# A change to a kernel

A Trainium2 kernel in raw Bass. Each change is traced through the code before it is run; then its result is given, and at the end why.

## The inputs

From the reference program:

~~~python
D_MODEL = 1024
BATCH = 1
SEQ = 256
DEPTH = 1
MIX_WIDTH = D_MODEL
HEAD_DIM = 64
ATTN_WIDTH = MIX_WIDTH // 2
N_Q_HEADS = ATTN_WIDTH // HEAD_DIM
N_KV_HEADS = 2
KV_GROUP = N_Q_HEADS // N_KV_HEADS
KV_WIDTH = N_KV_HEADS * HEAD_DIM
WINDOW = 128
ATTN_BLOCK = 128
LRU_WIDTH = MIX_WIDTH - ATTN_WIDTH
LRU_BLOCKS = 8
LRU_BLOCK_W = LRU_WIDTH // LRU_BLOCKS
CONV_WIDTH = 4
LRU_C = 8.0
IN_SPLITS = [ATTN_WIDTH, ATTN_WIDTH + KV_WIDTH, ATTN_WIDTH + 2 * KV_WIDTH, ATTN_WIDTH + 2 * KV_WIDTH + LRU_WIDTH]
IN_COLS = ATTN_WIDTH + 2 * KV_WIDTH + 2 * LRU_WIDTH
N_EXPERTS = 32
TOP_K = 4
D_EXPERT = D_MODEL
SWIGLU_LIMIT = 7.0
SWIGLU_ALPHA = 1.702
MOE_BLOCK = 256
EPS = 1e-6
DEPTH_2 = 2
GRID_W = 64
ROPE_THETA = 10000.0
Q_BLOCK = 128
MLA_HEADS = 8
MLA_Q_LORA = 256
MLA_KV_LORA = 128
MLA_NOPE = 64
MLA_ROPE = 32
MLA_V = 64
MLA_QK = MLA_NOPE + MLA_ROPE
GQA_HEADS = 8
GQA_KV_HEADS = 2
GQA_HEAD_DIM = 64
POOL_WINDOWS = (2, 4, 8, 16)
POOL_GROUPS = 4
POOL_GROUP = 128
CONV_W = 3
def setup_inputs(seed=0):
    out = dict(first_inputs(seed))
    for name, value in second_inputs(seed + 1).items():
        if name != "x":
            out[name + "_2"] = value
    return out
def setup_inputs(seed=0):
    import zlib
    import numpy as np
    out = dict(_drawn_inputs(seed))
    spreads = {}
    factors = {'b_rg_a': 8.0,
     'b_rg_x': 8.0,
     'sinks': 8.0,
     'b_router': 3.63,
     'b_gu': 6.686,
     'b_down': 8.0,
     'mla_q_norm_g_2': 6.686,
     'mla_q_head_g_2': 7.095,
     'mla_k_head_g_2': 6.75,
     'gqa_q_head_g_2': 8.0,
     'gqa_k_head_g_2': 8.0,
     'ffn_conv_b_2': 5.591}
    for name, (base, spread) in spreads.items():
        noise = np.random.default_rng([zlib.crc32(name.encode()), seed]).standard_normal(out[name].shape)
        drawn = base * np.exp(spread * noise) if base else spread * noise
        out[name] = __import__('jax').numpy.asarray(drawn.astype(out[name].dtype))
    for name, factor in factors.items():
        out[name] = (out[name] * factor).astype(out[name].dtype)
    return out
~~~

## The kernel

This version passes the check below. Parts that the changes do not touch are left out, as marked.

~~~python
from contextlib import ExitStack
import numpy as np
import concourse.bass as bass
from concourse import mybir
F32 = mybir.dt.float32
F32R = mybir.dt.float32r
I32 = mybir.dt.int32
U32 = mybir.dt.uint32
ALU = mybir.AluOpType
ACT = mybir.ActivationFunctionType
AX = mybir.AxisListType
P = 128
T = 256
TT = T // P
D = 1024
DT = D // P
EPS = 1e-6
HD = 64
NH = 8
NE = 32
# ... lines 21 to 28 left out
FEW = 64
FEWER = 32
LIMIT, ALPHA = 7.0, 1.702
RING = 24576
LRING = 10240
MRING = 16384
NI, NG, NB, NW = 4, 16, 6, 26
BR = (2, 1, 0)
FIRST = ("w_gq1", "w_po0", "w_gkv", "w_po1")
HEAP = 21600
# ... lines 39 to 45 stand in the diff
CLASSES = ((64, 1), (96, 2), (160, 3), (256, 4))
class Signal:
    def __init__(self, sem, per=0):
        self.sem, self.per = sem, per
    def at(self, count, run=None):
        return count if run is None else run * self.per + count
# ... lines 52 to 67 left out
        self.drain, self.prior, last = [], [], {}
# ... lines 69 to 83 left out
        self.at, self.over = {}, {}
# ... lines 85 to 157 left out
    at, off = {}, 0
    for k, v in parts.items():
        at[k] = (off, v.shape[1])
        off += v.shape[1]
    return np.concatenate(list(parts.values()), 1).astype(np.float32), at
VEC1 = {"b_ada": 48, "c": 8, "g_mix": 8, "conv_w": 16, "conv_b": 4, "b_rg_a": 4, "b_rg_x": 4, "lam": 4,
        "g_attn": 4, "g_lru": 4, "g_ffn": 8, "g_final": 8, "sinks": 8, "b_router": 32, "b_gu": NE * 16}
# ... lines 165 to 167 left out
    at, off = {}, 0
    for k, n in table.items():
        at[k] = (off, n)
        off += n
    return at, off
def build(nc, dram, out, stop=None):
    ctx = ExitStack()
    CAT = dram["const_at"]
    V1, V1N = columns(VEC1)
    V2, V2N = columns(VEC2)
    CN = dram["consts"].shape[1]
    def sb(name, shape, dt=F32):
        return ctx.enter_context(nc.sbuf_tensor(name, shape, dt))
    def signal(name, per=0):
        return Signal(ctx.enter_context(nc.semaphore(name)), per)
    with ctx:
        xT = sb("xT", [P, DT, T])
        consts = sb("consts_sb", [P, CN])
        vec1 = sb("vec1", [P, V1N])
        vec2_all = sb("vec2_all", [P, NL, V2N])
        vec2 = sb("vec2", [P, V2N])
        counts_i = sb("counts_i", [1, NE + 1], I32)
        with nc.sbuf_tensor("ring", [P, RING], F32) as ring, nc.sbuf_tensor("heap", [P, HEAP], F32) as heap:
            pass
        sb("layer_ring", [P, LRING])
# ... lines 193 to 199 stand in the diff
        def const(name, n=None):
            o, w = CAT[name]
            return consts[:, o:o + (n or w)]
        def v1(name, i=None):
# ... lines 204 to 208 left out
        class Carve:
            def __init__(self, spare=False):
                self.areas = [[heap, 0, HEAP]] + ([[ring, LRING + 2 * DT * T + 4 * UNIT, RING]] if spare else [])
            def __call__(self, *shape):
                n = int(np.prod(shape))
                for a in self.areas:
                    if a[1] + n <= a[2]:
                        ap = a[0][:, a[1]:a[1] + n]
                        a[1] += n
                        break
                else:
                    raise ValueError(f"no room for {shape}")
                if len(shape) == 2:
                    return ap.rearrange("p (a b) -> p a b", a=shape[0])
                if len(shape) == 3:
                    return ap.rearrange("p (a b c) -> p a b c", a=shape[0], b=shape[1])
                return ap
# ... lines 226 to 228 left out
        mix_cols = {"w_xr": 512, "w_xg": 512, "w_kv": 384, "w_q": 512, "wo_l": D, "wo_a": D}
# ... lines 230 to 235 left out
        EXPERT = [(f"gu{q}", 4 * D) for q in range(GU)] + [(f"dn{j}", 2 * D) for j in range(4)]
        exp_stream = Stream(EXPERT, RING)
# ... lines 238 to 243 left out
        lay_stream = Stream(layer, LRING, again=True)
        LAY_LAST = {"w_lat": "ckv", "w_gq0": "gq0", "w_gkv": "gk",
                    "w_uq": "uq3", "w_ukv": "uv1", "pool_w": "pl1", "up0": "up1"}
        def piece(stream, name, a, b=None):
            o = stream.at[name]
            ap = ring[:, o:o + stream.size[name]]
            return ap.rearrange("p (k n) -> p k n", k=a) if b is None else \
                ap.rearrange("p (k g n) -> p k g n", k=a, g=b)
# ... lines 252 to 255 left out
        exp_in = {n: signal(f"in_{n}", 16) for n, _ in EXPERT}
# ... lines 257 to 260 left out
        bias_sent, bias_in = signal("bias_sent"), signal("bias_in")
        bias_rows = nc.dram_tensor("bias_rows", (NE, 2 * D), F32, kind="Internal").ap()
        take = Carve()
        hT = take(DT, T)
        sq = take(DT, T)
# ... lines 266 to 300 stand in the diff
            + [("kd", "act"), ("v", "act"), ("q0", "act")] + [(f"s{h}", "dve") for h in range(4)] \
            + [("ssl", "dve"), ("q1", "act")] + [(f"s{h}", "dve") for h in range(4, NH)]
        MIXFILLS = Fills(first + [("pt0", "act", 0), ("pt1", "act", 1), ("o0", "act", 2), ("pt2", "act", 0), ("pt3", "act", 1),
                                  ("ad1", "act", 3), ("o1", "act", 2), ("pt4", "act", 0), ("pt5", "act", 1), ("at1", "dve", 3),
# ... lines 305 to 325 left out
        chosen_ready, gate_ready, slots_ready = signal("chosen_ready"), signal("gate_ready"), signal("slots_ready")
        h2T = hT
        htok = sq.rearrange("p a b -> p (a b)").rearrange("p (a b) -> p a b", a=TT)
        take_e = Carve()
# ... lines 330 to 347 stand in the diff
                                    router[:, :, 128:161])
        gate_of = router[:, :, 96:129]
# ... lines 350 to 355 stand in the diff
        up_full, up_taken = signal("up_full", R), signal("up_taken", R)
        g_ready, sig_ready, hid_ready = signal("g_ready", 2 * R), signal("sig_ready", 2 * R), signal("hid_ready", 2 * R)
        hidT_full, hidT_ready = signal("hidT_full", 2 * R), signal("hidT_ready", 2 * R)
        sg_full, sg_ready = signal("sg_full", R), signal("sg_ready", R)
        y_full, y_ready = signal("y_full", R), signal("y_ready", R)
        combined = signal("combined", R)
        pick_ready, pickg_ready = signal("pick_ready", 1), signal("pickg_ready", 1)
        bias_split, bias_ready, sel_ready = signal("bias_split"), signal("bias_ready"), signal("sel_ready", 1)
# ... lines 364 to 368 left out
        take = Carve(spare=True)
        L = {}
        tail = Carve()
        tail.areas[0][1] = HEAP - 3 * DT * T - 64
        assert tail.areas[0][1] >= SPLIT - (RING - LRING)
        take.areas[0][2] = tail.areas[0][1]
        L["sq"], L["rs"], L["mk"] = tail(NH, T), tail(NH, T), tail(NH, T)
        L["stat"], L["rq"] = tail(3, 8), tail(2, 2 * NH)
        xgain = L["mk"]
        xg2_end = SPLIT - (RING - LRING)
        xgain2 = heap[:, xg2_end - DT * T:xg2_end].rearrange("p (a b) -> p a b", a=DT)
# ... lines 380 to 383 left out
        L["cq"], L["ckv"], L["krope"] = take(2, T), take(T), take(T)
        L["gq"], L["gk"], L["gv"] = take(4, T), take(2, T), take(TT, P)
        L["pool"] = take(4, T + 2 * PAD)
        L["sumA"], L["sumB"] = take(T + 2 * PAD), take(T + 2 * PAD)
        L["mq"], L["mv"] = take(NH, T), take(TT, 512)
        L["gates"] = take(24, T)
        turned_at = [take(4, T) for _ in range(3)][0:2]
# ... lines 391 to 394 left out
        L["pT"] = L["sq"].rearrange("p a b -> p (a b)").rearrange("p (a b) -> p a b", a=4)
# ... lines 396 to 433 left out
        S = {name: signal(f"l_{name}", per) for name, per in {
            "vecs": 1, "sq1": 4, "var1": 1, "std1": 2, "xg": 2 * DT, "h1": 7, "lsq": 1, "lvar": 1, "lstd": 1, "lat": 1,
            "gsq": 1, "gvar": 1, "gstd": 1, "gn": 1, "rope_g": 1, "qvar": 1, "qstd": 1,
            "ksq": 1, "kvar": 2, "kstd": 1, "kn": 1, "rope_m": 3, "krope": 1, "mixed": 1,
            "nmax": 2 * NH, "fold": 2, "pnorm": 2 * NH, "merged": 4, "sq2": 4, "var2": 1, "std2": 1,
            "h2": 2, "vals": FT, "conv": FT, "silu": FT, "ffact": FT,
# ... lines 440 to 483 left out
        def by_count(eng, e, expert):
            n = eng.value_load(counts_i[0:1, bass.ds(e, 1)], min_val=0, max_val=T)
            def among(classes):
# ... lines 487 to 490 left out
                with eng.If(n <= most):
# ... lines 492 to 497 left out
        def _(sp):
            def last_of(name):
                sp.wait_ge(mix_full.sem, MIXFILLS.full(name))
            w_in = dram["w_in"].rearrange("(k p) n -> p k n", p=P)
            w_ada = dram["w_ada"].rearrange("(k p) n -> p k n", p=P)
            w_out = dram["w_out"].rearrange("(k p) n -> p k n", p=P)
            def load_ada(r, c):
                sp.dma_start(ada(r, c), w_ada[:, c, ADA * r:ADA * (r + 1)]).then_inc(ada_in[c].sem, 16)
            sp.dma_start(vec1[:, :], dram["vec1"]).then_inc(vec1_in.sem, 16)
            sp.dma_start(consts[:, 0:2 * P], dram["consts"][:, 0:2 * P]).then_inc(vec1_in.sem, 16)
            sp.dma_start(xT[:, :, :], dram["xT"].rearrange("(k p) t -> p k t", p=P)).then_inc(x_in.sem, 16)
# ... lines 509 to 512 left out
            for g, w in enumerate(("w_rg_a", "w_rg_x")):
                sp.dma_start(w_rg[:, 4 * g:4 * g + 4, :],
                             dram[w].rearrange("(t b) i j -> (b i) t j", b=2)).then_inc(rg_in.sem, 16)
# ... lines 516 to 524 left out
            sp.dma_start(consts[:, 2 * P:], dram["consts"][:, 2 * P:]).then_inc(late_in.sem, 16)
# ... lines 526 to 528 left out
            last_of("ad0")
            for name, k in (("wo_l", 4), ("wo_a", 0)):
                sp.dma_start(mix_piece(name), w_out[:, k:k + 4, :]).then_inc(mix_in[name].sem, 16)
            sp.dma_start(w_route, dram["w_router"].rearrange("(k p) n -> p k n", p=P)).then_inc(route_in.sem, 16)
            sp.dma_start(vec2_all[:, :, :], dram["vec2"]).then_inc(route_in.sem, 16)
            sp.dma_start(b_down, dram["b_down"]).then_inc(route_in.sem, 16)
            for c in range(DT):
                last_of("xr1" if c < 2 else "xg1" if c < 4 else "v" if c == 4 else "q1")
                load_ada(1, c)
            for c in range(DT):
                if c < DT - 1:
                    sp.wait_ge(ada_used.sem, DT - 1 + c + 1)
                else:
                    last_of("ad1")
                load_ada(2, c)
            sp.wait_ge(bias_sent.sem, 16)
            sp.wait_ge(merged_ready.sem, 1)
# ... lines 546 to 554 stand in the diff
                    if name.startswith("gu"):
                        sp.dma_start(piece(exp_stream, name, 1)[:, 0, :], gu[:, j, :]).then_inc(exp_in[name].sem, 16)
                    else:
                        sp.dma_start(piece(exp_stream, name, 1)[:, 0, :], dn[:, j // 2, j % 2, :]).then_inc(exp_in[name].sem, 16)
            def after_mixer(name):
                lo = exp_stream.at[name]
                return mix_full.sem, MIXFILLS.full("mo3" if mix_at["wo_l"] <= lo < MRING else "ad2")
# ... lines 562 to 575 stand in the diff
                sp.wait_ge(out_stored.sem, 16)
                return
            lay_names = [n for n, _ in layer]
            def load_layer(l, names, before):
                w_in2 = dram["w_in_2"][l].rearrange("(k p) n -> p k n", p=P)
                w_out2 = dram["w_out_2"][l].rearrange("(k p) n -> p k n", p=P)
                w_up = dram["ffn_w_up_2"][l].rearrange("(k p) (g n) -> p k g n", p=P, g=2)
                w_down = dram["ffn_w_down_2"][l].rearrange("(k p) n -> p k n", p=P)
                for name in names:
# ... lines 585 to 590 left out
                    elif before is None:
                        j = (lay_stream.at[name] + w - 1) // exp_stream.size["gu0"]
                        if j < GU - 1:
                            sp.wait_ge(gu_used.sem, gu_used.at(j + 1, NE - 1))
                        else:
                            sp.wait_ge(up_full.sem, up_full.at(R, NE - 1))
# ... lines 597 to 602 left out
                    if name == "w_lat":
                        sp.dma_start(piece(lay_stream, name, 8), w_in2[:, :, 0:416]).then_inc(here, 16)
                    elif name.startswith("w_gq"):
                        c = 416 + 256 * int(name[4])
                        sp.dma_start(piece(lay_stream, name, 8), w_in2[:, :, c:c + 256]).then_inc(here, 16)
                    elif name == "w_gkv":
                        dst = piece(lay_stream, name, 8)
# ... lines 610 to 615 left out
                    elif name.startswith("w_po"):
                        c = 1184 + 256 * int(name[4])
                        sp.dma_start(piece(lay_stream, name, 8), w_in2[:, :, c:c + 256]).then_inc(here, 16)
                    elif name == "w_uq":
                        sp.dma_start(piece(lay_stream, name, 2), dram["mla_w_uq_2"][l].rearrange("(k p) n -> p k n", p=P)) \
                          .then_inc(here, 16)
                    elif name == "w_ukv":
                        o = lay_stream.at[name]
                        sp.dma_start(ring[:, o:o + 1024], dram["mla_w_ukv_2"][l]).then_inc(here, 16)
                    elif name == "pool_w":
                        sp.dma_start(piece(lay_stream, name, 4), dram["pool_w_2"][l].rearrange("g c d -> c g d")) \
                          .then_inc(here, 16)
                    elif name.startswith("ga"):
                        n = int(name[2:])
                        c = 1696 + (n % 3) * D + 256 * (n // 3)
                        sp.dma_start(piece(lay_stream, name, 8), w_in2[:, :, c:c + 256]).then_inc(here, 16)
                    elif name.startswith("br"):
                        w_br = dram[("w_branch_mla_2", "w_branch_gqa_2", "w_branch_pool_2")[int(name[2])]][l]
                        c = 512 * int(name[3])
                        sp.dma_start(piece(lay_stream, name, 4), w_br.rearrange("(k p) n -> p k n", p=P)[:, :, c:c + 512]) \
                          .then_inc(here, 16)
                    elif name.startswith("wo"):
                        j = int(name[2])
                        sp.dma_start(piece(lay_stream, name, 8), w_out2[:, :, 256 * j:256 * (j + 1)]).then_inc(here, 16)
# ... lines 640 to 644 left out
                    elif name.startswith("down"):
                        j, c = int(name[4]), int(name[5])
                        sp.dma_start(piece(lay_stream, name, min(DN_K, FT - DN_K * c)),
                                     w_down[:, DN_K * c:min(DN_K * (c + 1), FT), 256 * j:256 * (j + 1)]).then_inc(here, 16)
# ... lines 649 to 656 left out
            for i in range(4):
                sp.wait_ge(lay_drained["dve"].sem, lay_drained["dve"].at(LF.drain[LF.index[f"dn{i}"]][1], NL - 1))
# ... lines 659 to 662 left out
        def _(pe):
# ... lines 664 to 822 left out
            for k in range(DT):
                pe.wait_ge(h_ready.sem, DT + k + 1)
                last = mm(b[0:NE, 0:T], w_route[:, k, :], h2T[:, k, :], start=k == 0, stop=k == DT - 1)
# ... lines 826 to 835 left out
            for t in range(TT):
                last = nc.tensor.transpose(b[:, NE * t:NE * (t + 1)], logits[:, P * t:P * (t + 1)], ident[0:NE, 0:NE])
# ... lines 838 to 843 left out
            mm(b[:, 0:NE], const("earlier"), chosen[:, 0, :], start=True, stop=True)
            mm(b[:, NE:2 * NE], const("ones"), chosen[:, 0, :], start=True, stop=False)
            mm(b[:, NE:2 * NE], const("earlier"), chosen[:, 1, :], start=False, stop=True)
# ... lines 847 to 849 left out
            both = (slice(0, FEW), slice(FEW, P))
            quarter = [slice(FEWER * j, FEWER * (j + 1)) for j in range(4)]
            def acc_of(f, c):
                return psum[4 + 2 * f + c // 2][:, T * (c % 2):T * (c % 2) + T]
            def gather(r, bank=2):
                for t in range(TT):
                    for f in range(2):
                        last = mm(psum[bank][both[f], :], pick[:, t, FEW * r:FEW * (r + 1)],
                                  htok[:, t, 512 * f:512 * (f + 1)], start=t == 0, stop=t == TT - 1)
                return last
            def turn_gathered(bank=0):
                for c in range(4):
                    last = nc.tensor.transpose(psum[bank][:, P * c:P * (c + 1)], x_tok[:, T * (c // 2) + c % 2:T * (c // 2 + 1):2], ident)
# ... lines 863 to 869 left out
            def turn_gates(r, o):
                for t in range(TT):
# ... lines 872 to 877 left out
            def gu_piece(k):
                return piece(exp_stream, f"gu{k // 2}", 2)[:, k % 2, :].rearrange("p (g f n) -> p g f n", g=2, f=2)
            def gu_input(x, k):
                return x[:, 2 * (k // 2 % 2) + k % 2, k // 4, :]
# ... lines 882 to 887 stand in the diff
            def biases():
                for g in range(2):
                    mm(psum[g], bias_sel.rearrange("p a b -> p (a b)"), bias_pair[:, g, :], start=True, stop=False,
                       skip_group_check=True)
# ... lines 892 to 899 left out
            def down_step(k, bank, x, o, n):
                wt = piece(exp_stream, f"dn{k // 2}", 2)[:, k % 2, :]
                for f in range(2):
                    last = mm(psum[bank][FEW * f:FEW * f + n, :], x[:, o:o + n], wt[:, 512 * f:512 * (f + 1)],
                              start=k == 0, stop=k == DT - 1)
                return last
            def down_at(k):
                c, f, b = k // 4, k // 2 % 2, k % 2
                return T * c + P * b + FEW * f
            def single(e, r, at, u, final):
# ... lines 910 to 919 left out
                last.then_inc(up_full.sem, u)
                pe.wait_ge(y_ready.sem, y_ready.at(R + at, e))
                pe.wait_ge(sg_ready.sem, sg_ready.at(R + at, e))
                combine(y_sb, sgT).then_inc(combined.sem, u)
# ... lines 924 to 930 left out
                for h in range(2):
# ... lines 932 to 934 left out
                    turn_hidden(3 if h == 0 else 1, hid[:, T * h:T * (h + 1)]).then_inc(hidT_full.sem, u)
                pe.wait_ge(g_ready.sem, g_ready.at(2 * (at + u), e))
                pe.wait_ge(x_ready.sem, x_ready.at(R + at + u, e))
                turn_gathered().then_inc(xT_full.sem, u)
                for k in range(DT):
# ... lines 940 to 946 stand in the diff
                last.then_inc(y_full.sem, u)
            def biases_few():
                for g in range(2):
                    for f in range(2):
                        for c in range(2):
                            mm(psum[2][quarter[2 * f + c], T * g:T * (g + 1)], bias_sel[:, f, 0:FEWER].bitcast(F32),
                               bias_pair.bitcast(F32)[:, g, T * c:T * (c + 1)],
                               start=g == 0, stop=False, skip_group_check=True)
            def gu_few(k, gate_done=None):
                wt = gu_piece(k)
                for g in range(2):
                    for f in range(2):
                        for c in range(2):
                            last = mm(psum[2][quarter[2 * f + c], T * g:T * (g + 1)], gu_input(xgC, k),
# ... lines 961 to 964 left out
            def few_at(k):
                c, f, b = k // 4, k // 2 % 2, k % 2
                return P * b + FEW * f + FEWER * c
            def double(e, r, at, u):
# ... lines 969 to 996 left out
                wide(DT - 1).then_inc(up_full.sem, u)
                few((DT - 2, DT - 1)).then_inc(up_full.sem, u)
                pe.wait_ge(sg_ready.sem, sg_ready.at(R + at, e))
                combine(y_sb, sgT).then_inc(combined.sem, u)
# ... lines 1001 to 1008 left out
                for h in range(2):
# ... lines 1010 to 1012 left out
                    turn_hidden(3 if h == 0 else 1, hid[:, T * h:T * (h + 1)]).then_inc(hidT_full.sem, u)
                pe.wait_ge(up_taken.sem, up_taken.at(to + u, e))
                pe.wait_ge(hid_ready.sem, hid_ready.at(2 * (to + u), e))
                turn_hidden(2, hid_c).then_inc(hidT_full.sem, 2 * u)
                pe.wait_ge(x_ready.sem, x_ready.at(R + at + 2 * u, e))
                turn_gathered().then_inc(xT_full.sem, u)
# ... lines 1019 to 1025 stand in the diff
                        last.then_inc(y_full.sem, u)
                    for k in (2 * j, 2 * j + 1):
                        last = down_step(k, 2, hidT, down_at(k), FEW)
                    last.then_inc(*((dn_used.sem, 1) if j < 3 else (y_full.sem, u)))
                pe.wait_ge(y_ready.sem, y_ready.at(R + to, e))
                combine(y_c, sgC).then_inc(combined.sem, u)
# ... lines 1032 to 1042 left out
            for t in range(TT):
                last = nc.tensor.transpose(b[0:NE, P * t:P * (t + 1)], gate[:, t, :], ident)
# ... lines 1045 to 1050 left out
            for d in range(DT):
                mm(acc[d], b_down[:, P * d:P * (d + 1)], gateT[0:NE, :], start=d % 2 == 0, stop=False,
# ... lines 1053 to 1055 left out
            with pe.Fori(0, NE) as e:
                by_count(pe, e, expert)
            pe.wait_ge(y_ready.sem, y_ready.at(R, NE))
            combine(y_sb, sgT).then_inc(combined.sem, R)
            pe.wait_ge(xT_ready.sem, xT_ready.at(R, NE))
# ... lines 1061 to 1337 left out
        def _(act):
# ... lines 1339 to 1352 left out
            f(small[:, 4:8], small[:, 0:4], ACT.Exp, scale=-1.0).then_inc(lam_exp.sem, 1)
# ... lines 1354 to 1359 left out
            for i in range(2):
                out_of(f"xr{i}", xr[:, 2 * i:2 * i + 2, 3:3 + T])
                drained(f"xr{i}")
# ... lines 1363 to 1387 left out
            f(lru_t, lru_t, ACT.Sqrt).then_inc(sqrt_ready.sem, 1)
# ... lines 1389 to 1393 left out
            f(sq_lru, lru_a, ACT.Square).then_inc(sqm_ready.sem, 1)
# ... lines 1395 to 1406 left out
            def turned(h):
                b = full(f"pt{h}")
                f(pT[:, h % 2, :], b[:, 0:384], ACT.Copy).then_inc(mix_drained["act"].sem, 1)
# ... lines 1410 to 1420 left out
            f(sq_attn, attnT, ACT.Square).then_inc(sqm_ready.sem, 1)
# ... lines 1422 to 1425 left out
            f(bias_pair[:, :, :], bias_raw, ACT.Copy).then_inc(bias_split.sem, 1)
            if stop == "mix":
                return
            for i in range(4):
                dve_drained(f"mo{i}")
                f(sq_x1[:, 2 * i:2 * i + 2, :], xT[:, 2 * i:2 * i + 2, :], ACT.Square).then_inc(sqm_ready.sem, 1)
# ... lines 1432 to 1436 left out
            out_of("lt", logits, lambda b: b[0:NE, 0:T])
# ... lines 1438 to 1440 left out
            for t in range(TT):
                ins = f(gexp[:, t, :], lg[:, t, :], ACT.Exp, bias=ntop[:, t, :])
            ins.then_inc(gate_exp.sem, 1)
            def gathered(at, e, bank):
                act.wait_ge(x_full.sem, x_full.at(at, e))
                return f(x_tok, psum[bank], ACT.Copy)
            def gated(at, u, e):
                for h in range(2):
                    act.wait_ge(g_ready.sem, g_ready.at(2 * at + (h + 1) * u, e))
                    f(act_s[:, T * h:T * (h + 1)], act_g[:, T * h:T * (h + 1)], ACT.Sigmoid, scale=ALPHA) \
                        .then_inc(sig_ready.sem, u)
            def next_input(at, u, e):
                act.wait_ge(xT_full.sem, xT_full.at(at, e))
                f(xgT.rearrange("p a b c -> p (a b c)"), psum[0], ACT.Copy).then_inc(xT_ready.sem, u)
            def single(e, at, u):
# ... lines 1456 to 1458 left out
                f(sgT, psum[3][:, 0:T], ACT.Copy).then_inc(sg_ready.sem, u)
                gathered(R + at + u, e, 2).then_inc(x_ready.sem, u)
                next_input(R + at + u, u, e)
                act.wait_ge(y_full.sem, y_full.at(at + u, e))
                f(y_sb, psum[2], ACT.Copy).then_inc(y_ready.sem, u)
            def double(e, at, u):
# ... lines 1465 to 1467 left out
                f(xgC.rearrange("p a b c -> p (a b) c"), psum[3].rearrange("p (q s) -> p q s", s=FEW)[:, :, 0:FEWER], ACT.Copy) \
# ... lines 1469 to 1471 left out
                f(act_sc, act_gc, ACT.Sigmoid, scale=ALPHA).then_inc(sig_ready.sem, 2 * u)
                act.wait_ge(combined.sem, combined.at(to, e))
                act.wait_ge(sg_full.sem, sg_full.at(to + u, e))
                f(sg_both, psum[3], ACT.Copy).then_inc(sg_ready.sem, 2 * u)
                gathered(R + to + u, e, 0).then_inc(x_ready.sem, u)
                next_input(R + to + u, u, e)
                act.wait_ge(y_full.sem, y_full.at(to, e))
                f(y_c, psum[3], ACT.Copy).then_inc(y_ready.sem, u)
                act.wait_ge(y_full.sem, y_full.at(to + u, e))
                f(y_sb, psum[2], ACT.Copy).then_inc(y_ready.sem, u)
# ... lines 1482 to 1488 left out
            f(x_tok, psum[2], ACT.Copy).then_inc(x_ready.sem, R)
            b = full("gT")
            f(gateT[0:NE, :], b[0:NE, 0:T], ACT.Copy).then_inc(mix_drained["act"].sem, 1)
# ... lines 1492 to 1499 stand in the diff
                f(L["sq"][:, 2 * i, :], hT[:, 2 * i, :], ACT.Square, scale=v1("g_final", 2 * i))
                f(L["sq"][:, 2 * i + 1, :], hT[:, 2 * i + 1, :], ACT.Square, scale=v1("g_final", 2 * i + 1)) \
                    .then_inc(S["sq1"].sem, 1)
            act.wait_ge(var_ready.sem, 5)
            for l in range(NL):
# ... lines 1505 to 1509 left out
                def out_of(name, dst, src=None, func=ACT.Copy, **kw):
# ... lines 1511 to 1517 left out
                def lead(n):
                    name, src, hi, _ = early_unit(n)
                    act.wait_ge(*lay_in.here(name, l))
                    f(hi, src, ACT.Copy).then_inc(S["whi"].sem, 1)
# ... lines 1522 to 1537 left out
                for i in range(2):
                    f(h_hi[:, 4 * i:4 * i + 4, :], L["h"][:, 4 * i:4 * i + 4, :], ACT.Copy).then_inc(S["hhi"].sem, 1)
# ... lines 1540 to 1618 left out
                def leading(n):
# ... lines 1620 to 1622 left out
                    f(hi, src, ACT.Copy).then_inc(S["whi"].sem, 1)
# ... lines 1624 to 1626 left out
                for i in range(2):
                    ready("hfull", i + 1)
                    f(h_hi[:, 4 * i:4 * i + 4, :], h_full[:, 4 * i:4 * i + 4, :], ACT.Copy).then_inc(S["hhi"].sem, 1)
                leading(3)
                ready("h2", 2)
                for ft in range(FT + 2):
# ... lines 1633 to 1649 left out
                    if ft >= 2:
                        ready("ffact", ft - 1)
                        f(f_hi[:, ft - 2, :], ff_t[:, (ft - 2) % 4, :], ACT.Copy).then_inc(S["fhi"].sem, 1)
# ... lines 1653 to 1662 left out
        def _(dve):
# ... lines 1664 to 1680 left out
            v.tensor_tensor(small[:, 0:4], small[:, 0:4], v1("lam"), ALU.max).then_inc(lam_exp_in.sem, 1)
            o = V1["b_rg_a"][0]
            v.tensor_scalar(small[:, 24:32], vec1[:, o:o + 8], 0.5, None, ALU.mult).then_inc(decay_ready.sem, 1)
# ... lines 1684 to 1696 left out
            v.tensor_scalar(decay, p4, 2.0, None, ALU.mult).then_inc(decay_ready.sem, 1)
            v.tensor_scalar(decay2, p4, -4.0, None, ALU.mult).then_inc(decay_ready.sem, 1)
# ... lines 1699 to 1730 left out
            v.tensor_tensor(gel, gel, xg, ALU.mult).then_inc(gel_poly.sem, 1)
# ... lines 1732 to 1738 left out
            v.tensor_scalar(lru_a, lru_a, -1.0, 1.0, ALU.mult, ALU.add).then_inc(a_ready.sem, 1)
# ... lines 1740 to 1750 left out
            def masked(half):
# ... lines 1752 to 1762 left out
                v.tensor_tensor(stat[:, 3, :, hs], sinks, stat[:, 0, :, hs], ALU.subtract).then_inc(negmax_ready.sem, 1)
            def normalized(half):
# ... lines 1765 to 1770 left out
                v.tensor_tensor(probs[:, hs, P:3 * P], probs[:, hs, P:3 * P],
                                stat[:, 5, 1, hs].unsqueeze(2).to_broadcast([P, 4, T]), ALU.mult).then_inc(probs_ready.sem, 1)
# ... lines 1773 to 1844 left out
            v.tensor_scalar(slot[:, :, 0:NE], slot[:, :, 0:NE], -1.0, None, ALU.add).then_inc(slots_ready.sem, 1)
# ... lines 1846 to 1866 left out
            v.tensor_tensor(gate, gexp, gsum[:, :, 1:2].to_broadcast([P, TT, NE]), ALU.mult).then_inc(gate_ready.sem, 1)
            v.memset(y_sb, 0.0).then_inc(y_ready.sem, R)
# ... lines 1869 to 1872 left out
            v.tensor_copy(router[:, 0, 60:61], gsum[:, 0, 0:1]).then_inc(slots_ready.sem, 1)
            def gate_part(h, u):
                part = slice(T * h, T * (h + 1))
                v.tensor_scalar(act_g[:, part], psum[0][:, part], LIMIT, None, ALU.min).then_inc(g_ready.sem, u)
            def up_part(h, at, u, e):
                part = slice(T * h, T * (h + 1))
                ins = v.tensor_scalar(act_u[:, part], psum[1][:, part], LIMIT, -LIMIT, ALU.min, ALU.max)
# ... lines 1880 to 1884 left out
                v.scalar_tensor_tensor(out=act_u[:, part], in0=act_u[:, part], scalar=1.0, in1=act_g[:, part],
# ... lines 1886 to 1888 left out
                v.tensor_tensor(hid[:, part], act_u[:, part], act_s[:, part], ALU.mult).then_inc(hid_ready.sem, u)
            def hidden_part(h, at, u, e):
                dve.wait_ge(hidT_full.sem, hidT_full.at(2 * at + (h + 1) * u, e))
                v.tensor_copy(hidT[:, T * h:T * (h + 1)], psum[3 if h == 0 else 1][:, 0:T]).then_inc(hidT_ready.sem, u)
            def wide_hidden(at, u, e):
# ... lines 1894 to 1897 left out
                dve.wait_ge(up_full.sem, up_full.at(at + u, e))
# ... lines 1899 to 1907 left out
            def double(e, at, u):
# ... lines 1909 to 1912 left out
                dve.wait_ge(up_full.sem, up_full.at(to + u, e))
                v.tensor_scalar(act_gc, psum[2][:, 0:T], LIMIT, None, ALU.min).then_inc(g_ready.sem, 2 * u)
                v.tensor_scalar(act_uc, psum[2][:, T:2 * T], LIMIT, -LIMIT, ALU.min, ALU.max).then_inc(up_taken.sem, u)
                dve.wait_ge(g_ready.sem, g_ready.at(2 * (to + u), e))
                dve.wait_ge(up_taken.sem, up_taken.at(to + u, e))
                v.scalar_tensor_tensor(out=act_uc, in0=act_uc, scalar=1.0, in1=act_gc, op0=ALU.add, op1=ALU.mult) \
# ... lines 1919 to 1921 left out
                v.tensor_tensor(hid_c, act_uc, act_sc, ALU.mult).then_inc(hid_ready.sem, 2 * u)
# ... lines 1923 to 1925 left out
                v.tensor_copy(hidT_c, psum[2][:, 0:T]).then_inc(hidT_ready.sem, 2 * u)
            def expert(e, rounds):
# ... lines 1928 to 1930 left out
                    else:
                        single(e, at, u, at + u == R)
                dve.wait_ge(sg_full.sem, sg_full.at(R, e))
# ... lines 1934 to 1941 stand in the diff
            c.mark(v.tensor_copy(gains[:, 0:NL, :], vec2_all[:, :, V2["attn_norm"][0]:V2["attn_norm"][0] + DT]))
            c.step(v.memset(gains[:, NL, :], 0.0))
            c.step(v.tensor_tensor(gain0, gains[:, 0, :], v1("g_final"), ALU.mult))
            for k in range(DT + 1):
                if k < DT:
                    v.scalar_tensor_tensor(out=hT[:, k, :], in0=psum[4 + k // 2][:, T * (k % 2):T * (k % 2) + T],
                                           scalar=modT[:, 40 + k:41 + k], in1=xT[:, k, :], op0=ALU.mult, op1=ALU.add) \
                        .then_inc(x2_ready.sem, 1)
                if k >= 1:
                    dve.wait_ge(x2_ready.sem, k)
                    v.tensor_scalar(xgain[:, k - 1, :], hT[:, k - 1, :], gain0[:, k - 1:k], None, ALU.mult) \
                        .then_inc(S["xg"].sem, 1)
            dve.wait_ge(fin_full.sem, 1)
            c.step(v.tensor_scalar(c2, psum[3][:, 0:T], 1.0 / D, EPS, ALU.mult, ALU.add))
            v.reciprocal(c2, c2).then_inc(var_ready.sem, 1)
            dve.wait_ge(var_ready.sem, 5)
            for l in range(NL):
# ... lines 1959 to 1984 left out
                taken(v.scalar_tensor_tensor(out=r1, in0=full("ss1")[:, 0:T], scalar=1.0 / D, in1=c2, op0=ALU.mult,
# ... lines 1986 to 2155 left out
                for i in range(4):
# ... lines 2157 to 2159 left out
                    for k in (2 * i, 2 * i + 1):
                        v.tensor_scalar(xgain2[:, k, :], xT[:, k, :], v2("ffn_norm", k), None, ALU.mult).then_inc(S["xg"].sem, 1)
# ... lines 2162 to 2181 left out
                for ft in range(FT + 2):
# ... lines 2183 to 2210 left out
                    if ft < FT:
# ... lines 2212 to 2215 left out
                        v.tensor_copy(L["stat"][:, 0, 0:1], L["stat"][:, 0, 1:2]).then_inc(S["conv"].sem, 1)
# ... lines 2217 to 2220 left out
                def added(i):
# ... lines 2222 to 2224 left out
                    for k in (2 * i, 2 * i + 1):
                        g = gains[:, bass.ds(l + 1, 1), k:k + 1].rearrange("p a b -> p (a b)")
                        v.tensor_scalar(xgain[:, k, :], xT[:, k, :], g, None, ALU.mult).then_inc(S["xg"].sem, 1)
# ... lines 2228 to 2235 left out
        def _(pool):
            g = nc.gpsimd
            g.memset(xr[:, :, 0:3], 0.0).then_inc(zeroed.sem, 1)
# ... lines 2239 to 2286 left out
def kernel(**inputs):
# ... lines 2288 to 2327 left out
    arrays, dram = {}, {"const_at": const_at}
    for name, a in sent.items():
        arrays[f"in_{name}"] = np.ascontiguousarray(a)
        dram[name] = nc.dram_tensor(f"in_{name}", a.shape, F32, kind="ExternalInput").ap()
# ... lines 2332 to 2335 left out
~~~

## The check

Each version is built for the chip and then run in the instruction-level simulator with its race detector on. The run must end, and the outputs must be finite and agree with the reference within bounds. A version can fail by a data race, a semaphore race, a deadlock, NaN or inf, wrong values, a read of memory that it has not written, or a refusal by the build. The simulator fills memory that was never written with NaN and refuses most reads of bytes that still belong to an earlier tile.

## Change 1, to the kernel above

~~~diff
--- before.py
+++ after.py
@@ -39,7 +39,9 @@
 UNIT = 2048
 DN_K = UNIT // T
 GU = 4
+STAGE = HEAP - TT * 320 - 4 * UNIT
 SPLIT = 2 * DT * T + 4 * UNIT + 2 * FT * T
+BIAS = STAGE - 2 * 512 - 2 * FEW
 STOP = None
 LCH = {"dve": 125, "pool": 23}
 ROUNDS = 4
@@ -193,7 +195,7 @@
         h_hi, h_lo = sb("h_hi", [P, DT, T], F32R), sb("h_lo", [P, DT, T], F32R)
         w_hi, w_lo = sb("w_hi", [P, 2, UNIT], F32R), sb("w_lo", [P, 2, UNIT], F32R)
         f_hi, f_lo = sb("f_hi", [P, FT, T], F32R), sb("f_lo", [P, FT, T], F32R)
-        sb("between", [P, 16384 - LRING])
+        sb("between", [P, RING + BIAS - LRING - SPLIT])
         bias_pair = sb("bias_pair", [P, 2, 512], F32R)
         bias_sel = sb("bias_sel", [P, 2, FEW], F32R)
         psum = [ctx.enter_context(nc.psum_tensor(f"bank{b}", [P, 512], F32))[:, :] for b in range(8)]
@@ -266,35 +268,37 @@
         rstd = take(2, T)
         modT = take(48)
         scale1, scale2 = take(8), take(8)
+        vtok = take(TT, P)
+        decay, decay2 = take(4), take(4)
+        small_done = take(1)
+        mod_rows = take(512)
+        w_rg = take(2 * 4, 64)
+        small = take(64)
+        stat = take(8, 2, NH)
+        attnT = take(4, T)
+        w_route = take(DT, NE)
+        b_down = take(D)[0:NE, :]
+        probs = take(NH, 384)
+        pT = take(2, 384)
+        assert take.areas[0][1] <= STAGE, take.areas
+        take = Carve()
+        take.areas[0][1:] = [STAGE, STAGE + 4 * UNIT]
         qT = take(4, T)
         kT = take(2, T)
-        vtok = take(TT, P)
         xr = take(4, 3 + T)
         xg = take(4, T)
         xc = take(4, T)
         lru_a, lru_u = take(4, T), take(4, T)
         lru_t = take(4, T)
-        decay, decay2 = take(4), take(4)
-        small_done = take(1)
-        mod_rows = take(512)
-        w_rg = take(2 * 4, 64)
-        small = take(64)
-        probs = take(NH, 384)
-        pT = take(2, 384)
-        stat = take(8, 2, NH)
-        attnT = take(4, T)
-        w_route = take(DT, NE)
-        assert take.areas[0][1] <= 19800, take.areas
-        b_down = heap[0:NE, 19800:19800 + D]
         xn = sq
         merged = sq
         flat_probs = probs.rearrange("p a b -> p (a b)")
         lru_h = flat_probs[:, 1024:2048].rearrange("p (a b) -> p a b", a=4)
         gel = flat_probs[:, 2048:3072].rearrange("p (a b) -> p a b", a=4)
         sq_lru, sq_attn = lru_t, hT[:, 0:4, :]
-        sq_x1 = heap[:, 7500:7500 + DT * T].rearrange("p (a b) -> p a b", a=DT)
+        sq_x1 = flat_probs[:, 0:DT * T].rearrange("p (a b) -> p a b", a=DT)
         bias_cols = qT.rearrange("p a b -> p (a b)")[:, 0:512]
-        bias_raw = lru_a.rearrange("p a b -> p (a b)").rearrange("p (a b) -> p a b", a=2)
+        bias_raw = hT[:, 4:8, :].rearrange("p a b -> p (a b)").rearrange("p (a b) -> p a b", a=2)
         logits = attnT[0:NE, 0, :]
         first = [("ss1", "dve"), ("bg", "act"), ("ad0", "act"), ("at0", "dve"), ("xr0", "act"), ("xr1", "act"), ("xg0", "act"),
                  ("xg1", "act")] + [(f"rg{i}", "act") for i in range(4)] \
@@ -330,18 +334,19 @@
         take_e.areas[0][1] = 2 * DT * T + 2 * T + 64
         x_tok = take_e(512)
         xgT = take_e(4, 2, FEW)
-        act_g, act_u, act_s = take_e(512), take_e(512), take_e(512)
-        hid, hidT, y_sb = take_e(512), take_e(512), take_e(512)
+        hidT, y_sb = take_e(512), take_e(512)
         sg_both = take_e(2 * T)
         sgT, sgC = sg_both[:, 0:T], sg_both[:, T:2 * T]
+        act_g, act_u, act_s = take_e(512), take_e(512), take_e(512)
         xgC = take_e(4, 2, FEWER)
-        act_gc, act_uc, act_sc, hid_c, hidT_c = take_e(T), take_e(T), take_e(T), take_e(T), take_e(T)
-        y_c = take_e(512)
+        act_gc, act_uc, act_sc = take_e(T), take_e(T), take_e(T)
+        hid, hid_c, hidT_c = act_u, act_uc, act_gc
+        y_c = x_tok
         pick, pickg = take_e(TT, T), take_e(TT, 2 * T)
         gateT = take_e(T)
-        expert_end = take_e.areas[0][1]
+        assert take_e.areas[0][1] <= BIAS, take_e.areas
+        staged = [heap[:, STAGE + UNIT * j:STAGE + UNIT * (j + 1)] for j in range(4)]
         router_at = HEAP - TT * 320
-        assert expert_end <= router_at, (expert_end, router_at)
         router = heap[:, router_at:HEAP].rearrange("p (a b) -> p a b", a=TT)
         lg, top8, top4, gsum = router[:, :, 0:32], router[:, :, 32:40], router[:, :, 40:48], router[:, :, 48:50]
         ntop, chosen, gate, slot = (router[:, :, 54:55], router[:, :, 64:96], router[:, :, 96:128],
@@ -350,6 +355,8 @@
         gexp, rest_lg = router[:, :, 192:224], router[:, :, 224:256]
         R = ROUNDS
         gu_used, dn_used = signal("gu_used", GU - 1), signal("dn_used", 3)
+        stage_in = [signal(f"stage_in{j}", 16) for j in range(4)]
+        moved = {"dve": signal("moved_by_dve", 2), "act": signal("moved_by_act", 2)}
         x_full, x_ready = signal("x_full", R), signal("x_ready", R)
         xT_full, xT_ready = signal("xT_full", R), signal("xT_ready", R)
         gate_full = signal("gate_full", R)
@@ -546,9 +553,13 @@
             for g in range(4):
                 sp.dma_start(bias_raw[NE * g:NE * (g + 1)],
                              bias_rows.rearrange("e (b f n) -> f e b n", b=2, f=2)[g % 2]).then_inc(bias_in.sem, 16)
+            def down_rows(e):
+                return dram["w_down"][e].rearrange("(f c p b) n -> p c f (b n)", f=2, c=2, b=2)
+            def load_staged(e, j):
+                sp.dma_start(staged[j], down_rows(e)[:, j // 2, j % 2, :]).then_inc(stage_in[j].sem, 16)
             def load_expert(e, free, names):
                 gu = dram["w_gu"][e].rearrange("(q p b) n -> p q (b n)", p=P, b=2)
-                dn = dram["w_down"][e].rearrange("(f c p b) n -> p c f (b n)", f=2, c=2, b=2)
+                dn = down_rows(e)
                 for name in names:
                     sp.wait_ge(*free(name))
                     j = int(name[2])
@@ -562,14 +573,20 @@
             def after_expert(e):
                 def free(name):
                     j = int(name[2])
-                    if name.startswith("gu"):
-                        return (gu_used.sem, gu_used.at(j + 1, e)) if j < GU - 1 else (up_full.sem, up_full.at(R, e))
-                    return (dn_used.sem, dn_used.at(j + 1, e)) if j < 3 else (y_full.sem, y_full.at(R, e))
+                    return (gu_used.sem, gu_used.at(j + 1, e)) if j < GU - 1 else (up_full.sem, up_full.at(R, e))
                 return free
             exp_names = [name for name, _ in EXPERT]
+            last_of("s7")
+            for j in range(4):
+                load_staged(1, j)
             load_expert(0, after_mixer, exp_names[0:2] + exp_names[4:8] + exp_names[2:4])
-            with sp.Fori(0, NE - 1) as e:
-                load_expert(e + 1, after_expert(e), exp_names)
+            with sp.Fori(0, NE - 2) as e:
+                load_expert(e + 1, after_expert(e), exp_names[0:4])
+                for j in range(4):
+                    by = moved["dve" if j < 2 else "act"]
+                    sp.wait_ge(by.sem, by.at(j % 2 + 1, e + 1))
+                    load_staged(e + 2, j)
+            load_expert(NE - 1, after_expert(NE - 2), exp_names[0:4])
             if stop == "moe":
                 sp.wait_ge(xin_ready.sem, 8)
                 sp.dma_start(out.rearrange("(k p) t -> p k t", p=P), xT[:, :, :]).then_inc(out_stored.sem, 16)
@@ -882,6 +899,9 @@
             def gu_arrived(e, k):
                 if k % 2 == 0:
                     pe.wait_ge(exp_in[f"gu{k // 2}"].sem, exp_in[f"gu{k // 2}"].at(16, e))
+            def down_arrived(e, j):
+                by = moved["dve" if j < 2 else "act"]
+                pe.wait_ge(by.sem, by.at(j % 2 + 1, e))
             def gu_freed(last, k):
                 if k % 2 and k < DT - 1:
                     last.then_inc(gu_used.sem, 1)
@@ -940,7 +960,7 @@
                     if k % 4 == 0:
                         pe.wait_ge(hidT_ready.sem, hidT_ready.at(2 * at + (k // 4 + 1) * u, e))
                     if r == 0 and k % 2 == 0:
-                        pe.wait_ge(exp_in[f"dn{k // 2}"].sem, exp_in[f"dn{k // 2}"].at(16, e))
+                        down_arrived(e, k // 2)
                     last = down_step(k, 2, hidT, down_at(k), FEW)
                     if final and k % 2 and k < DT - 1:
                         last.then_inc(dn_used.sem, 1)
@@ -1019,7 +1039,7 @@
                 pe.wait_ge(hidT_ready.sem, hidT_ready.at(2 * (to + u), e))
                 for j in range(4):
                     if r == 0:
-                        pe.wait_ge(exp_in[f"dn{j}"].sem, exp_in[f"dn{j}"].at(16, e))
+                        down_arrived(e, j)
                     for k in (2 * j, 2 * j + 1):
                         last = down_step(k, 3, hidT_c, few_at(k), FEWER)
                     if j == 3:
@@ -1492,8 +1512,19 @@
             act.wait_ge(xT_full.sem, R)
             f(xgT.rearrange("p a b c -> p (a b c)"), psum[0], ACT.Copy).then_inc(xT_ready.sem, R)
             act.wait_ge(slots_ready.sem, 2)
+            for j in (2, 3):
+                act.wait_ge(exp_in[f"dn{j}"].sem, 16)
+            f(router[:, 0, 62:63], router[:, 0, 60:61], ACT.Copy).then_inc(moved["act"].sem, 2)
             with act.Fori(0, NE) as e:
                 by_count(act, e, expert)
+                with act.If(e < NE - 1):
+                    for j in (2, 3):
+                        act.wait_ge(stage_in[j].sem, stage_in[j].at(16, e))
+                        if j == 2:
+                            act.wait_ge(dn_used.sem, dn_used.at(3, e))
+                        else:
+                            act.wait_ge(y_full.sem, y_full.at(R, e))
+                        f(piece(exp_stream, f"dn{j}", 1)[:, 0, :], staged[j], ACT.Copy).then_inc(moved["act"].sem, 1)
             for i in range(4):
                 act.wait_ge(x2_ready.sem, 2 * i + 2)
                 f(sq[:, 2 * i:2 * i + 2, :], hT[:, 2 * i:2 * i + 2, :], ACT.Square).then_inc(sq_ready.sem, 1)
@@ -1934,8 +1965,16 @@
                 select_gates(e + 1).then_inc(pickg_ready.sem, 1)
                 dve.wait_ge(up_full.sem, up_full.at(R, e))
                 select_bias(e + 1).then_inc(sel_ready.sem, 1)
+            for j in (0, 1):
+                dve.wait_ge(exp_in[f"dn{j}"].sem, 16)
+            v.tensor_copy(router[:, 0, 61:62], gsum[:, 0, 0:1]).then_inc(moved["dve"].sem, 2)
             with dve.Fori(0, NE) as e:
                 by_count(dve, e, expert)
+                with dve.If(e < NE - 1):
+                    for j in (0, 1):
+                        dve.wait_ge(stage_in[j].sem, stage_in[j].at(16, e))
+                        dve.wait_ge(dn_used.sem, dn_used.at(j + 1, e))
+                        v.tensor_copy(piece(exp_stream, f"dn{j}", 1)[:, 0, :], staged[j]).then_inc(moved["dve"].sem, 1)
             dve.wait_ge(route_in.sem, 48)
             dve.wait_ge(combined.sem, combined.at(R, NE))
             c = Chain(dve, fin_chain)
~~~

### Trace

1. The hunks in order.
   - Constants: `STAGE` = 21600 − 640 − 8192 = 12768 and `BIAS` = 12768 − 1024 − 128 = 11616.
   - `between` is resized, which moves `bias_pair` and `bias_sel`.
   - The heap carve is reordered. `qT` through `lru_t` move to the staging area, `b_down` and `sq_x1` move, and `bias_raw` becomes `hT[:, 4:8]`.
   - Expert carve: `hid`, `hid_c`, `hidT_c` and `y_c` become aliases, and `staged` is added.
   - Six semaphores are added: `stage_in` 0–3 and `moved` for dve and act.
   - SP: down weights for experts 1 to 31 go to `staged`; the loop runs to NE − 2 with a tail load.
   - PE: `down_arrived` replaces the `exp_in` waits at two places.
   - ACT and DVE: a start-up increment of 2, then two copies per expert from `staged` into `dn`.

2. Does `bias_pair` land at heap `BIAS`? Its ring offset is LRING + SPLIT + RING + BIAS − LRING − SPLIT = RING + BIAS, so heap 11616 to 12640. `bias_sel` follows to 12768 = `STAGE`. The width of `between` is 13664 − 512·FT. FT is not shown, so its sign cannot be formed here.

3. First carve, in floats: `hT`, `sq` 4096; `rstd` 4608; `modT` and scales 4672; `vtok` 4928; decays 4936; `small_done` 4937; `mod_rows` 5449; `w_rg` 5961; `small` 6025; `stat` 6153; `attnT` 7177; `w_route` 7433; `b_down` 8457; `probs` 11529; `pT` 12297. That is within 12768. Staging set: `qT` 13792, `kT` 14304, `xr` 15340, `xg` 16364, `xc` 17388, `lru_a` 18412, `lru_u` 19436, `lru_t` 20460, within 20960. Expert carve: from 4672, `xgT` ends 5696, `y_sb` 6720, `sg_both` 7232, `act_s` 8768, `xgC` 9024, `act_sc` 9792, `pickg` 11328, `gateT` 11584, within 11616. Both asserts hold.

4. `pT` (11529 to 12297) overlaps `bias_pair`. Can ACT write `bias_pair` while PE still reads `pT`? ACT drains the `o` fills into `attnT` and squares it (`f(sq_attn, attnT, ...)`) before `f(bias_pair[:, :, :], bias_raw, ...)`. The last `o` fill being full means its `pT` reads ended.

5. `bias_raw` in `hT[:, 4:8]`: is PE still projecting from `hT` when the DMA lands? SP earlier ran `last_of(... "q1")` for `load_ada(1, 5..7)`, and q1 is the last projection in the printed fill list. The later `h2T` write over it needs the second norm, hence ACT's `sq_x1` squares, which follow the bias copy on the FIFO ScalarE queue.

6. `sq_x1` at 8457 to 10505 overlaps `lru_h` (9481 to 10505). ACT writes it after `dve_drained(f"mo{i}")`; mo needs `merged`, hence finished mixer reads. `pick` and `pickg` overwrite it only after routing, which consumed that norm. `b_down` (7433 to 8457) underlies `act_g`, `act_u` and `act_s`: PE issues the `b_down` matmuls before its `Fori`, and DVE's first `act_g` write depends on later PE output. `y_sb` memset (6208) touches `logits` (6153 to 6409), whose transposes fed the gates DVE has already computed.

7. First staged loads: `last_of("s7")`, after `bias_sent` ≥ 16 and `merged_ready` ≥ 1. `qT` and `kT` are last read for scores by s7. `bias_cols`, in `qT`, has left for DRAM under `bias_sent`. `lru_t` as `sq_lru` is read by ssl, which precedes s7 on PE. For `lru_a`, the old code overwrote all of it after the same `merged_ready` wait; that alone is not proof, but the lru half of `merged` is the end of the `xr`, `xc`, `xg`, `lru_u` chain. The exact `merged_ready` producer line is left out.

8. Counts. Start-up: `moved` = 2 on each engine after `exp_in` dn ≥ 16. PE at e = 0 waits 1 and 2. After expert 0, DVE waits `stage_in` 16, `dn_used` 1 then 2, copies, and `moved` reaches 3 then 4. PE at e = 1 waits 3 and 4. SP at e = 0 waits `at(1, 1)` = 3 and `at(2, 1)` = 4, then loads expert 2. Middle e = 15: SP waits 33 and 34, set after expert 15, then loads 17; DVE after expert 16 waits `stage_in` 272, the seventeenth load. Last SP trip e = 29 loads staged 31, and the tail loads gu for 31. After e = 30 DVE and ACT copy for 31 with `stage_in` 496; at e = 31 the `If` skips. All 31 loads are consumed.

9. Is there a cycle? SP's gu loads for e + 1 need only PE progress in expert e. SP's `moved` wait needs copies after expert e, which need staged e + 1, issued one trip earlier. ACT's copy of dn3 waits `y_full.at(R, e)`, which its own expert code has already met. DVE waits `dn_used`, fed by `hidT`, which DVE has already supplied. No wait points forward.

10. Each `stage_in[j]` has one DMA in flight, since the next is issued only after `moved`, whose copy awaited the previous 16. Each `moved` has one incrementing engine. This matches the Trainium skill's DMA page, which asks for one semaphore per in-flight slot.

11. Write over a live `dn` piece? DVE waits `dn_used.at(j + 1, e)`; ACT waits 3 and `y_full` R, all raised by PE's last reading matmul. The final-round guard in `double` is left out; `single` shows `if final and k % 2`.

12. Aliases. `hid` over `act_u` is an in-place elementwise product; DVE awaits `hidT_full` in `hidden_part` before copying, so PE has read `hid` before a later round reuses it. `hidT_c` over `act_gc`: the sigmoid fed `hid_c`, and `hidT_c` is written after those transposes. The next `act_gc` write waits on a later few gate from PE, issued after the down steps that read `hidT_c`. `y_c` over `x_tok`: ACT's `next_input` waits `xT_full`, so PE has turned `x_tok` before the `y_c` copy; the next `x_tok` write follows a gather that PE issues after `combine(y_c, sgC)`. The Trainium skill's TensorE page says matmuls complete in program order, which closes that pair.

13. Operand legality: the copies are F32, SBUF to SBUF, 128 by 2048 on both sides. ACT's `router[:, 0, 60:61]` read follows `slots_ready` ≥ 2, raised by DVE's write of that column. Columns 61 and 62 meet no printed slice. `act.If(e < NE - 1)` uses a loop value in the style of `eng.If(n <= most)`.

14. End: `xgain` = `L["mk"]` at 19488 overlaps `staged[3]` (18912 to 20960), and `L["sq"]` at 15392 overlaps `staged[1]` and `staged[2]`. DVE waits `combined.at(R, NE)`, which follows PE's use of expert 31's pieces and so the last staged reads; ACT waits `x2_ready`.

15. No fault follows from the printed lines. The riskiest new access is the staged load over the mixer buffers, closed by `last_of("s7")` with the `bias_sent` and `merged_ready` waits. Residual doubt lies in the unseen `between` width, the semaphore total and the left-out mixer reads. The forecast is a pass.

Verdict before the run: it passes the check (chance of passing: 77 in 100).

### Result

The version passed the check. It also gave the right result on a Trainium2 chip.

## Why change 1 passed

A near version failed with a data race:

~~~text
RaceCondition: Single-core race (core 0)
WRITE(bias_pair) without proper synchronization with prior op WRITE(heap) that updates stage_in1 to 16, but this WRITE only waited on stage_in1 >= 0. The prior op is SDMA packets on HWDGE queue of SP (qSPDynamicHW) engines 0,1,2,3,4,5,6,7,8,9,10,11,12,13,14,15 (#49 on engine 0).
Prior Instruction I-124 :  SP DMACopy out=[dt.float32@heap_set+14816:[[21600, 128], [1, 2048]]] in=[dt.float32@in_w_down_set+1572864:[[2048, 128], [1, 2048]]] queue=qSPDynamicHW mode=Copy oob_is_err=True cce_op=AluOpType.bypass single_packet=False ant_dge_precooked=True  update:S[stage_in1]+=16
[cut]
~~~

From that version to this one (the hunks that bear on the fault; 3 others are left out):

~~~diff
--- before.py
+++ after.py
@@ -42,4 +42,5 @@
 STAGE = HEAP - TT * 320 - 4 * UNIT
 SPLIT = 2 * DT * T + 4 * UNIT + 2 * FT * T
+BIAS = STAGE - 2 * 512 - 2 * FEW
 STOP = None
 LCH = {"dve": 125, "pool": 23}
@@ -195,5 +196,5 @@
         w_hi, w_lo = sb("w_hi", [P, 2, UNIT], F32R), sb("w_lo", [P, 2, UNIT], F32R)
         f_hi, f_lo = sb("f_hi", [P, FT, T], F32R), sb("f_lo", [P, FT, T], F32R)
-        sb("between", [P, 16384 - LRING])
+        sb("between", [P, RING + BIAS - LRING - SPLIT])
         bias_pair = sb("bias_pair", [P, 2, 512], F32R)
         bias_sel = sb("bias_sel", [P, 2, FEW], F32R)
@@ -334,16 +335,15 @@
         x_tok = take_e(512)
         xgT = take_e(4, 2, FEW)
-        hid, hidT, y_sb = take_e(512), take_e(512), take_e(512)
+        hidT, y_sb = take_e(512), take_e(512)
         sg_both = take_e(2 * T)
         sgT, sgC = sg_both[:, 0:T], sg_both[:, T:2 * T]
-        pick, pickg = take_e(TT, T), take_e(TT, 2 * T)
-        gateT = take_e(T)
-        assert take_e.areas[0][1] <= STAGE - D, take_e.areas
         act_g, act_u, act_s = take_e(512), take_e(512), take_e(512)
         xgC = take_e(4, 2, FEWER)
         act_gc, act_uc, act_sc = take_e(T), take_e(T), take_e(T)
-        hid_c, hidT_c = act_uc, act_gc
-        y_c = take_e(512)
-        assert take_e.areas[0][1] <= STAGE, take_e.areas
+        hid, hid_c, hidT_c = act_u, act_uc, act_gc
+        y_c = x_tok
+        pick, pickg = take_e(TT, T), take_e(TT, 2 * T)
+        gateT = take_e(T)
+        assert take_e.areas[0][1] <= BIAS, take_e.areas
         staged = [heap[:, STAGE + UNIT * j:STAGE + UNIT * (j + 1)] for j in range(4)]
         router_at = HEAP - TT * 320
~~~

The easiest break was the new staged load landing on `bias_pair`. SP issues `load_staged(1, j)` after `last_of("s7")`, and no printed line orders it against ACT's `f(bias_pair[:, :, :], bias_raw, ACT.Copy)`. Placement keeps them apart: `sb("between", [P, RING + BIAS - LRING - SPLIT])` puts `bias_pair` at heap 11616 to 12640 and `bias_sel` at 12640 to 12768, which is `STAGE`. `assert take_e.areas[0][1] <= BIAS` keeps the expert buffers below it.

The near version had `16384 - LRING`, which puts `bias_pair` at heap `SPLIT` − 8192 = 4096 + 512·FT. Its message names a write to heap+14816, `staged[1]`, 2048 long, and a source at 1572864 = 1048576 + 524288, which is expert 1, j = 1. The later write to `bias_pair` had waited only on `stage_in1 >= 0`. The message is cut before naming it; likely it is ACT's copy. An overlap needs FT from 19 to 24; FT is left out.

The kernel before the change had that same placement, but no staged loads into the heap. The rule is that an engine access to bytes that an earlier DMA writes must be ordered after that DMA's completion, as by a wait on its completion semaphore, or the bytes must be disjoint. It comes from the message and the DMA page of the Trainium skill. The near version was not run on the chip.

The trace in hindsight. The forecast was right. Step 2 decided it: it put `bias_pair` and `bias_sel` just below `STAGE`, though it never said that the staged load and ACT's bias copy have nothing ordering them. Step 15 ranked the mixer buffers as riskiest instead. Step 11 is false where it says that the final-round guard in `double` is left out: the printed `last.then_inc(*((dn_used.sem, 1) if j < 3 else (y_full.sem, u)))` has no guard, and `double(e, r, at, u)` takes no `final`. The recounted carves (12297, 20460, 11584) and semaphore values (34, 272, 496) hold. The pass settles the open width of `between`, 13664 − 512·FT, and the semaphore total. Steps 4, 7 and 11 lean on left-out lines: the `o` drains, the `merged_ready` producer and the calls that decide whether `double` is always an expert's last round.

To carry over. When a change adds DMA loads into memory that a separately placed tensor aliases by offset, compute that tensor's range against the load's, and where they meet look for a wait on the load's completion semaphore.
